# A change to a kernel

A Trainium2 kernel in raw Bass. Each change is traced through the code before it is run; then its result is given, and at the end why.

## The inputs

From the reference program:

~~~python
D_MODEL = 2048
BATCH = 1
SEQ = 512
DEPTH = 1
DEC_BATCH = 8
DEC_SEQ = 8
PAST_LEN = 4096
PAGE_SIZE = 128
POOL_WIDTH = D_MODEL // 2
POOL_WINDOWS = (2, 4, 8, 16)
POOL_GROUPS = len(POOL_WINDOWS)
POOL_GROUP_DIM = POOL_WIDTH // POOL_GROUPS
POOL_BUF = max(POOL_WINDOWS) - 1
LRU_WIDTH = D_MODEL
LRU_BLOCKS = 16
LRU_BLOCK_DIM = LRU_WIDTH // LRU_BLOCKS
CONV_WIDTH = 4
CONV_BUF = CONV_WIDTH - 1
LRU_C = 8.0
IN_COLS = 2 * POOL_WIDTH + 2 * LRU_WIDTH + 2 * D_MODEL
DEEPNORM_ALPHA = (2.0 * DEPTH) ** 0.25
DEEPNORM_BETA = (8.0 * DEPTH) ** -0.25
LN_EPS = 1e-5
kernel_name = "hybrid_pool_rglru_gated_merge_step"
_drawn_inputs = setup_inputs
def setup_inputs(seed: int = 0) -> dict:
    key = jax.random.key(seed)
    ks = jax.random.split(key, 24)
    nrm = lambda k, shape, s: jax.random.normal(k, shape, jnp.float32) * s
    a_base = jax.random.uniform(ks[14], (DEPTH, LRU_WIDTH), jnp.float32, 0.9, 0.999)
    sig = a_base ** (1.0 / LRU_C)
    lru_L = jnp.log(sig) - jnp.log1p(-sig)
    return {
        "x_prompt": nrm(ks[0], (BATCH, SEQ, D_MODEL), 1.0),
        "x_sample": nrm(ks[1], (DEC_BATCH, DEC_SEQ, D_MODEL), 1.0),
        "state_pool": nrm(ks[2], (DEPTH, DEC_BATCH, POOL_BUF, POOL_WIDTH), 1.0),
        "state_conv": nrm(ks[3], (DEPTH, DEC_BATCH, CONV_BUF, LRU_WIDTH), 1.0),
        "state_h": nrm(ks[4], (DEPTH, DEC_BATCH, LRU_WIDTH), 0.5),
        "w_in": nrm(ks[5], (DEPTH, D_MODEL, IN_COLS), D_MODEL ** -0.5),
        "b_merge": nrm(ks[6], (DEPTH, 2, D_MODEL), 0.02),
        "pool_w": nrm(ks[7], (DEPTH, POOL_GROUPS, POOL_GROUP_DIM, POOL_GROUP_DIM), POOL_GROUP_DIM ** -0.5),
        "pool_scale": 1.0 + nrm(ks[8], (DEPTH, POOL_WIDTH), 0.1),
        "conv_w": nrm(ks[9], (DEPTH, CONV_WIDTH, LRU_WIDTH), CONV_WIDTH ** -0.5),
        "conv_b": nrm(ks[10], (DEPTH, LRU_WIDTH), 0.02),
        "lru_wa": nrm(ks[11], (DEPTH, LRU_BLOCKS, LRU_BLOCK_DIM, LRU_BLOCK_DIM), LRU_BLOCK_DIM ** -0.5),
        "lru_ba": nrm(ks[12], (DEPTH, LRU_WIDTH), 0.02),
        "lru_wx": nrm(ks[13], (DEPTH, LRU_BLOCKS, LRU_BLOCK_DIM, LRU_BLOCK_DIM), LRU_BLOCK_DIM ** -0.5),
        "lru_bx": nrm(ks[15], (DEPTH, LRU_WIDTH), 0.02),
        "lru_L": lru_L,
        "w_proj_a": nrm(ks[16], (DEPTH, POOL_WIDTH, D_MODEL), DEEPNORM_BETA * POOL_WIDTH ** -0.5),
        "w_proj_b": nrm(ks[17], (DEPTH, LRU_WIDTH, D_MODEL), DEEPNORM_BETA * LRU_WIDTH ** -0.5),
        "w_out": nrm(ks[18], (DEPTH, D_MODEL, D_MODEL), DEEPNORM_BETA * D_MODEL ** -0.5),
        "ln_g": 1.0 + nrm(ks[19], (DEPTH, D_MODEL), 0.02),
        "ln_b": nrm(ks[20], (DEPTH, D_MODEL), 0.02),
    }
def setup_inputs(seed=0):
    import zlib
    import numpy as np
    out = dict(_drawn_inputs(seed))
    spreads = {}
    factors = {'b_merge': 8.0,
     'pool_scale': 7.027,
     'lru_ba': 8.0,
     'lru_bx': 7.555,
     'ln_g': 2.906,
     'ln_b': 2.87}
    for name, (base, spread) in spreads.items():
        noise = np.random.default_rng([zlib.crc32(name.encode()), seed]).standard_normal(out[name].shape)
        drawn = base * np.exp(spread * noise) if base else spread * noise
        out[name] = __import__('jax').numpy.asarray(drawn.astype(out[name].dtype))
    for name, factor in factors.items():
        out[name] = (out[name] * factor).astype(out[name].dtype)
    return out
~~~

## The kernel

This version passes the check below. Parts that the changes do not touch are left out, as marked.

~~~python
from contextlib import ExitStack
import concourse.bass as bass
from concourse import mybir
P = 128
F32 = mybir.dt.float32
F32R = mybir.dt.float32r
ALU = mybir.AluOpType
ACT = mybir.ActivationFunctionType
ds = bass.ds
INPUTS = ["x_prompt", "x_sample", "state_pool", "state_conv", "state_h", "w_in", "b_merge", "pool_w",
          "pool_scale", "conv_w", "conv_b", "lru_wa", "lru_ba", "lru_wx", "lru_bx", "lru_L",
          "w_proj_a", "w_proj_b", "w_out", "ln_g", "ln_b"]
def build(nc, a, host, out):
    SEQ, D = a["x_prompt"].shape[1:]
    NSEQ, NEW = a["x_sample"].shape[:2]
    HIST, PW = a["state_pool"].shape[2:]
    CH = a["state_conv"].shape[2]
    TAPS = CH + 1
    GROUPS = a["pool_w"].shape[1]
    GD = PW // GROUPS
    SAMP = NSEQ * NEW
    T = SEQ + SAMP
    TH = T // 2
    DT, PT_ = D // P, PW // P
    BLOCKS = a["lru_wa"].shape[1]
    CK = 4
    RING = 4
    WIDTHS = (2, 4, 8, 16)
    ALPHA = 2.0 ** 0.25
    EPS = 1e-5
    XT = SEQ // P
    PSEG, CSEG = HIST + NEW, CH + NEW
    PEXT = HIST + SEQ + NSEQ * PSEG
    CEXT = CH + SEQ + NSEQ * CSEG
    XE = CEXT - CH
    XEH = XE // 2
    SROWS = 1 + NSEQ
    PROWS, CROWS = HIST + SAMP, CH * SROWS
    COL_UA, COL_GA, COL_UB = 0, PW, 2 * PW
    COL_GB, COL_MA = COL_UB + D, COL_UB + 2 * D
    COL_MB = COL_MA + D
    PER_GATE, PER_POOL, PER_PROJA, PER_LRU, PER_PROJB, PER_OUT = 8, 16, 12, 8, 8, 8
    Q_GATE = 0
    Q_POOL = Q_GATE + DT // 2 * PER_GATE
    Q_PROJA = Q_POOL + GROUPS * PER_POOL
    Q_LRU = Q_PROJA + DT // 2 * PER_PROJA
    Q_PROJB = Q_LRU + BLOCKS * PER_LRU
    Q_OUT = Q_PROJB + DT // 2 * PER_PROJB
    Q_END = Q_OUT + DT // 2 * PER_OUT
    x_prompt = a["x_prompt"][0].rearrange("(t p) d -> t p d", p=P)
    x_sample = a["x_sample"].rearrange("b s d -> (b s) d")
    y_prompt = out[0][0].rearrange("(t p) d -> t p d", p=P)
    y_sample = out[1].rearrange("b s d -> (b s) d")
    w_in, w_pa, w_pb, w_out = a["w_in"][0], a["w_proj_a"][0], a["w_proj_b"][0], a["w_out"][0]
    gate_b_dram = nc.dram_tensor("gate_b_scratch", (DT, P, T), F32, kind="Internal").ap()
    part_a_dram = nc.dram_tensor("part_a_scratch", (DT, P, T), F32, kind="Internal").ap()
    DVE_TILES, POOL_TILES = (0, 1, 2, 4), (3,)
    ROW_STORES = NSEQ + 7
    STORES = 1 + XT + 1
    XBLOCKS = DT // CK
    X_BANKS = XBLOCKS * (XT + 1)
    SETUP_BANKS = X_BANKS + 5
    with ExitStack() as ctx:
        def sem(name):
            return ctx.enter_context(nc.semaphore(name))
        def alloc(stack, name, shape, dt=F32):
            return stack.enter_context(nc.sbuf_tensor(name, shape, dt))
        xh = alloc(ctx, "xh", [P, DT, T], F32R)
        xl = alloc(ctx, "xl", [P, DT, T], F32R)
        weight_raw = alloc(ctx, "weight_raw", [P, RING, CK, P])
        weight_hi = alloc(ctx, "weight_hi", [P, RING, CK, P], F32R)
        weight_lo = alloc(ctx, "weight_lo", [P, RING, CK, P], F32R)
        ident = alloc(ctx, "ident", [P, P])
# ... lines 74 to 85 left out
        CONV_W, CONV_B, LRU_BA, LRU_BX, LRU_L = 0, TAPS * DT, (TAPS + 1) * DT, (TAPS + 2) * DT, (TAPS + 3) * DT
# ... lines 87 to 108 left out
        with ExitStack() as s:
            z = alloc(s, "z", [P, XT + 1, D])
            gamma = alloc(s, "gamma", [P, D])
            beta = alloc(s, "beta", [P, D])
            out_sb = [alloc(s, f"out_sb{i}", [P, T]) for i in range(2)]
            stats = alloc(s, "stats", [P, XT + 1, DT, 6])
            moments = alloc(s, "moments", [P, XT + 1, 2])
            rstd = [alloc(s, f"rstd{i}", [P, XT + 1]) for i in range(4)]
        big = ctx.enter_context(nc.sbuf_tensor("big_region", [P, 2 * DT * T], F32))
        with ExitStack() as s:
            conv_x_hi = alloc(s, "conv_x_hi", [P, CEXT], F32R)
            conv_x_lo = alloc(s, "conv_x_lo", [P, CEXT], F32R)
# ... lines 121 to 143 left out
            alloc(s, "below_merged", [P, 876])
            merged = alloc(s, "merged", [P, T])
            rows_sb = alloc(s, "rows_sb", [P, 3, 4 * P])
        ps = ctx.enter_context(nc.psum_tensor("ps", [P, 8, 512], F32))
        def pair(i, n=TH):
            return ps[:, 2 * i:2 * i + 2, 0:n]
        def halves(ap):
            return ap.rearrange("p (h n) -> p h n", h=2)
        def f32(ap):
            return ap.bitcast(F32)
# ... lines 154 to 164 left out
        weight_hi_ready, weight_lo_ready, chunk_done = sem("weight_hi_ready"), sem("weight_lo_ready"), sem("chunk_done")
# ... lines 166 to 191 left out
        gated_ready, merge_ready, merged_hi, merged_lo = sem("gated_ready"), sem("merge_ready"), sem("merged_hi"), sem("merged_lo")
        rows_turned, rows_ready = sem("rows_turned"), sem("rows_ready")
        z_loaded, moments_ready, shift_ready = sem("z_loaded"), sem("moments_ready"), sem("shift_ready")
        pool_scaled, pool_normed = sem("pool_scaled"), sem("pool_normed")
        out_copied, out_turned, z_added, z_stats = sem("out_copied"), sem("out_turned"), sem("z_added"), sem("z_stats")
        norm_step, root_var, centred, normed = sem("norm_step"), sem("root_var"), sem("centred"), sem("normed")
        stored, rows_stored = sem("stored"), sem("rows_stored")
        block = ctx.enter_context(nc.Block())
        def wait(eng, s, value):
            if isinstance(value, int) and value <= 0:
                return
            eng.wait_ge(s, value)
        def rounds(i, per, q0):
            return i * (per // RING) + q0 // RING
# ... lines 206 to 210 left out
        TURNED_BEFORE = [9, 13, 17] + [X_BANKS] * (PER_GATE - 3)
        SPLIT_BEFORE = [5, 9, 13, 17] + [X_BANKS] * (PER_GATE - 4)
# ... lines 213 to 217 left out
                done = before[q]
                chunk(q)
        PROJB_FIRST = [(m, c) for m in range(2) for c in range(DT // CK - 1)] + [(m, DT // CK - 1) for m in range(2)]
        def store(eng, t):
            if t < XT:
                eng.dma_start(y_prompt[t], z[:, t]).then_inc(stored, 16)
            else:
                eng.dma_start(y_sample, z[0:SAMP, t]).then_inc(stored, 16)
        @block.sync
        def _(sync):
            def tile(w, m, r, j, base=0, rows=D, paired=0):
                w = w[:, base:base + min(w.shape[1] - base, D)].rearrange("k (m n) -> k m n", n=P)
                for k in range(j, j + rows // (CK * P)):
                    if paired and k % 2 and k + 1 < paired:
                        wait(sync, weight_lo_ready, r * RING + (k + 2 - RING))
                    elif not paired or k % 2 or k == 0:
                        wait(sync, weight_lo_ready, r * RING + (k + 1 - RING))
                    sync.dma_start(weight_raw[:, k % RING],
                                   w[(k - j) * CK * P:(k - j + 1) * CK * P, ds(m, 1), :].rearrange("(c p) o n -> p c (o n)", p=P))\
                        .then_inc(raw_landed[k % RING], 16)
            def load_x(c):
                cols = slice(c * CK * P, (c + 1) * CK * P)
                sync.dma_start(x_rows[:, 0:XT, cols], a["x_prompt"][0][:, cols].rearrange("(t p) d -> p t d", p=P)).then_inc(x_landed[c], 16)
                sync.dma_start(x_rows[0:SAMP, XT, cols], x_sample[:, cols]).then_inc(x_landed[c], 16)
            def load_chunk(q):
                c, m = divmod(q, 2)
                wait(sync, weight_lo_ready, q + 1 - RING)
                sync.dma_start(weight_raw[:, q % RING],
                               w_in[c * CK * P:(c + 1) * CK * P, COL_MB + m * P:COL_MB + (m + 1) * P].rearrange("(c p) n -> p c n", p=P))\
                    .then_inc(raw_landed[q % RING], 16)
            def gate(i):
                for m in range(2):
                    tile(w_in, i * 2 + m, rounds(i, PER_GATE, Q_GATE), 4 * m, COL_MB)
            load_x(0)
            for q in range(PER_GATE):
                load_chunk(q)
                if q in (0, 1, 3):
                    load_x(q // 2 + 1 + q % 2)
            sync.dma_start(conv_state[:, :], a["state_conv"][0].rearrange("b s d -> (b s) d")).then_inc(states_landed, 16)
            sync.dma_start(h_state[:, :], a["state_h"][0]).then_inc(states_landed, 16)
            sync.dma_start(pool_state[:, :], a["state_pool"][0].rearrange("b s d -> (b s) d")).then_inc(states_landed, 16)
            sync.dma_start(out[5][0][:, 0:HIST - NEW, :], a["state_pool"][0][:, NEW:, :]).then_inc(stored, 16)
            with sync.Fori(1, DT // 2) as i:
                gate(i)
            with sync.Fori(0, GROUPS) as g:
                for n, part in enumerate((COL_UA, COL_UA + P, COL_GA, COL_GA + P)):
                    tile(w_in, g * (GD // P), rounds(g, PER_POOL, Q_POOL), 4 * n, part)
            with sync.Fori(0, DT // 2) as i:
                for m in range(2):
                    tile(w_in, i * 2 + m, rounds(i, PER_PROJA, Q_PROJA), 4 * m, COL_MA, paired=PER_PROJA)
                for m in range(2):
                    tile(w_pa, i * 2 + m, rounds(i, PER_PROJA, Q_PROJA), 8 + 2 * m, rows=PW, paired=PER_PROJA)
            with sync.Fori(0, BLOCKS) as n:
                tile(w_in, n, rounds(n, PER_LRU, Q_LRU), 0, COL_UB)
                tile(w_in, n, rounds(n, PER_LRU, Q_LRU), 4, COL_GB)
            for j, (m, c) in enumerate(PROJB_FIRST):
                wait(sync, weight_lo_ready, Q_PROJB + j + 1 - RING)
                sync.dma_start(weight_raw[:, j % RING],
                               w_pb[c * CK * P:(c + 1) * CK * P, m * P:(m + 1) * P].rearrange("(c p) n -> p c n", p=P))\
                    .then_inc(raw_landed[j % RING], 16)
            for w, q0, first in ((w_pb, Q_PROJB, 1), (w_out, Q_OUT, 0)):
                with sync.Fori(first, DT // 2) as i:
                    for m in range(2):
                        tile(w, i * 2 + m, rounds(i, 8, q0), 4 * m)
            for n, t in enumerate(DVE_TILES):
                sync.wait_ge(normed, n + 1)
                store(sync, t)
            sync.wait_ge(stored, 16 * STORES)
            sync.wait_ge(rows_stored, 16 * ROW_STORES)
        @block.gpsimd
        def _(pool):
# ... lines 289 to 359 left out
            def merge_inputs(i):
                for m in range(2):
                    wait(pool, merge_ready, i * 2 + (m - 1))
                    pool.wait_ge(params_ready, 1)
                    pool.dma_start(gate_in[m][:, :], gate_b_dram[ds(i * 2 + m, 1)].rearrange("o p n -> (o p) n"))\
                        .then_inc(gate_loaded[m], 16)
                    pool.dma_start(part_in[m][:, :], part_a_dram[ds(i * 2 + m, 1)].rearrange("o p n -> (o p) n"))\
                        .then_inc(gate_loaded[m], 16)
# ... lines 368 to 373 left out
            for b in range(NSEQ):
                src = rows(0, b // per)[b % per * NEW * PT_:(b % per + 1) * NEW * PT_, :]
                pool.dma_start(pool_new[b].rearrange("s j p -> (s j) p"), src).then_inc(rows_stored, 16)
            pool.dma_start(out[2][0].rearrange("b s (j p) -> (b s j) p", p=P), rows(1, 0)[0:HIST * PT_, :]).then_inc(rows_stored, 16)
            pool.dma_start(out[4][0].rearrange("b (j p) -> (b j) p", p=P), rows(1, 1)[0:DT, :]).then_inc(rows_stored, 16)
            pool.dma_start(out[7][0].rearrange("b (j p) -> (b j) p", p=P), rows(1, 2)[0:NSEQ * DT, :]).then_inc(rows_stored, 16)
            pool.dma_start(out[3][0].rearrange("b s (j p) -> (b s j) p", p=P), rows(2, 3)[0:CH * DT, :]).then_inc(rows_stored, 16)
            conv_new = out[6][0].rearrange("b s (j p) -> (b s j) p", p=P)
            for c in range(3):
                pool.dma_start(conv_new[c * P:(c + 1) * P, :], rows(2, c)).then_inc(rows_stored, 16)
            with pool.Fori(2, DT // 2) as i:
                merge_inputs(i)
            pool.wait_ge(chunk_done, Q_OUT)
            for t in range(XT):
                pool.dma_start(z[:, t], x_prompt[t]).then_inc(z_loaded, 16)
            pool.dma_start(z[0:SAMP, XT], x_sample).then_inc(z_loaded, 16)
            pool.dma_start(gamma[:, :], a["ln_g"].partition_broadcast(P)).then_inc(z_loaded, 16)
            pool.dma_start(beta[:, :], a["ln_b"].partition_broadcast(P)).then_inc(z_loaded, 16)
            for n, t in enumerate(POOL_TILES):
                pool.wait_ge(centred, n + 1)
                pool.tensor_tensor(z[:, t], z[:, t], gamma[:, :], ALU.mult).then_inc(pool_scaled, 1)
                pool.wait_ge(pool_scaled, n + 1)
                pool.tensor_tensor(z[:, t], z[:, t], beta[:, :], ALU.add).then_inc(pool_normed, 1)
        @block.scalar
        def _(act):
            def split(r, j):
                act.wait_ge(raw_landed[j % RING], r * 16 + 16 * (j // RING + 1))
                wait(act, chunk_done, r * RING + (j + 1 - RING))
                act.activation(weight_hi[:, j % RING], weight_raw[:, j % RING], ACT.Copy).then_inc(weight_hi_ready, 1)
            def steps(r, per, tail, own, last=False):
                for j in range(per):
                    if not (last and j + 3 >= per):
                        split(r, j + 3)
                    tail(j)
                    own(j)
            act.dma_start(ident[:, :], host["identity"]).then_inc(ident_landed, 16)
            act.dma_start(counts[:, :], host["reciprocals"]).then_inc(consts_landed, 16)
            for row, name in ((CONV_W, "conv_w"), (CONV_B, "conv_b"), (LRU_BA, "lru_ba"), (LRU_BX, "lru_bx"), (LRU_L, "lru_L")):
                v = a[name].rearrange("o (n p) -> (o n) p", p=P) if len(a[name].shape) == 2 else \
                    a[name].rearrange("o k (n p) -> (o k n) p", p=P)
                act.dma_start(chan_rows[row:row + v.shape[0], :], v).then_inc(consts_landed, 16)
            act.dma_start(bias_rows[0:2 * DT, :], a["b_merge"].rearrange("o k (n p) -> (o k n) p", p=P)).then_inc(consts_landed, 16)
            act.dma_start(bias_rows[2 * DT:, :], a["pool_scale"].rearrange("o (n p) -> (o n) p", p=P)).then_inc(consts_landed, 16)
            def round_x(s):
                c, t, n = x_step(s)
                act.wait_ge(setup_turned, s + 1)
                act.activation(xh[:, CK * c:CK * c + CK, t * P:t * P + n],
                               setup_bank(s)[:, 0:CK * n].rearrange("p (k n) -> p k n", n=n), ACT.Copy).then_inc(setup_hi, 1)
            setup_order(round_x, lambda q: split(0, q), SPLIT_BEFORE)
            act.wait_ge(param_step, 1)
# ... lines 424 to 495 left out
                def own(j):
                    if j in (4, 8):
                        m = j // 4 - 1
                        act.wait_ge(chunk_done, r * RING + j)
                        wait(act, part_ready, i * 2 + (m - 1))
                        act.wait_ge(params_ready, 1)
                        act.activation(halves(ma_tanh[m][:, :]), pair(m), ACT.Tanh, bias=gate_col(0, i * 2 + m), scale=0.5)\
                            .then_inc(ma_tanh_ready, 1)
# ... lines 504 to 563 left out
            def merge_round(m):
                act.wait_ge(merge_ready, m + 1)
                act.wait_ge(params_ready, 1)
                act.activation(xh[:, ds(m, 1), :].rearrange("p o n -> p (o n)"), merged[:, :], ACT.Copy, scale=0.5).then_inc(merged_hi, 1)
            def merge_tail(i):
                return lambda j: merge_round(i * 2 + 1) if j == 1 else None
# ... lines 570 to 573 left out
            for b in range(3):
                act.activation(rows_sb[:, b], ps[:, 4 + b], ACT.Copy).then_inc(rows_ready, 1)
            with act.Fori(1, DT // 2) as i:
                proj_b(i, merge_tail(i - 1))
            def out_copy(i, m, r, j):
                act.wait_ge(chunk_done, r * RING + j)
                wait(act, out_turned, i * 2 + (m - 1))
                act.activation(halves(out_sb[m][:, :]), pair(m), ACT.Copy).then_inc(out_copied, 1)
            def out_tail(i, r):
                return lambda j: out_copy(i, 1, r, 0) if j == 0 else None
            def project(i, tail, last=False):
                r = rounds(i, PER_OUT, Q_OUT)
                steps(r, PER_OUT, tail, lambda j: out_copy(i, 0, r, 4) if j == 4 else None, last)
            project(0, merge_tail(DT // 2 - 1))
            with act.Fori(1, DT // 2 - 1) as i:
                project(i, out_tail(i - 1, rounds(i, PER_OUT, Q_OUT)))
            project(DT // 2 - 1, out_tail(DT // 2 - 2, rounds(DT // 2 - 1, PER_OUT, Q_OUT)), last=True)
            out_copy(DT // 2 - 1, 1, Q_END // RING, 0)
            act.wait_ge(norm_step, 2)
            act.activation(rstd[1][:, :], rstd[0][:, :], ACT.Sqrt).then_inc(root_var, 1)
            act.wait_ge(shift_ready, 1)
            for t in POOL_TILES:
                act.activation(z[:, t], z[:, t], ACT.Identity, bias=rstd[3][:, t:t + 1], scale=rstd[2][:, t:t + 1])\
                    .then_inc(centred, 1)
            for n, t in enumerate(POOL_TILES):
                act.wait_ge(pool_normed, n + 1)
                store(act, t)
        @block.vector
        def _(dve):
            def split(r, j):
                dve.wait_ge(weight_hi_ready, r * RING + (j + 1))
                dve.tensor_tensor(weight_lo[:, j % RING], weight_raw[:, j % RING], f32(weight_hi[:, j % RING]),
                                  ALU.subtract).then_inc(weight_lo_ready, 1)
            def steps(r, per, tail, own, last=False):
                for j in range(per):
                    if not (last and j + 3 >= per):
                        split(r, j + 3)
                    tail(j)
                    own(j)
            def rest_x(s):
# ... lines 614 to 616 left out
                dve.tensor_tensor(xl[:, CK * c:CK * c + CK, cols], setup_bank(s)[:, 0:CK * n].rearrange("p (k n) -> p k n", n=n),
                                  f32(xh[:, CK * c:CK * c + CK, cols]), ALU.subtract).then_inc(setup_taken, 1)
            setup_order(rest_x, lambda q: split(0, q), SPLIT_BEFORE)
            dve.wait_ge(setup_turned, X_BANKS + 1)
            src = setup_bank(X_BANKS)
            dve.tensor_copy(chan[:, :], src[:, 0:P])
            dve.tensor_scalar(bias_m[:, :], src[:, P:P + 2 * DT + PT_], 0.5, None, ALU.mult).then_inc(setup_taken, 1)
            count = 0
            def param(ins):
                nonlocal count
                count += 1
# ... lines 628 to 738 left out
            def lru_tail(n):
                X = slice(0, XE)
# ... lines 741 to 784 left out
                def own(j):
                    if j == 4:
                        dve.wait_ge(conv_ext_ready, n + 1)
                        dve.wait_ge(pads_zero, 3)
                        dve.tensor_scalar(conv_x[:, 0:XE], conv_ext[:, 0:XE], chan[:, ds(n + CONV_W, 1)], chan[:, ds(n + CONV_B, 1)],
                                          ALU.mult, ALU.add).then_inc(tap_done[0], 1)
                        for k in range(1, TAPS):
                            dve.wait_ge(tap_done[k - 1], n + 1)
                            dve.scalar_tensor_tensor(out=conv_x[:, 0:XE], in0=conv_ext[:, k:k + XE], scalar=chan[:, ds(n + (CONV_W + k * DT), 1)],
                                                     in1=conv_x[:, 0:XE], op0=ALU.mult, op1=ALU.add).then_inc(tap_done[k], 1)
                    if j == 6:
                        dve.wait_ge(conv_hi, n + 1)
                        dve.tensor_tensor(conv_x_lo[:, 0:XE], conv_x[:, 0:XE], f32(conv_x_hi[:, 0:XE]), ALU.subtract).then_inc(conv_lo, 1)
                        dve.wait_ge(small_hi_ready, n + 1)
                        dve.tensor_tensor(small_lo[:], small_raw[:], f32(small_hi[:]), ALU.subtract).then_inc(small_lo_ready, 1)
# ... lines 800 to 816 left out
            def merge_tail(i, r):
                def tail(j):
                    if j == 0:
                        merge(i, 1, r, 0)
                    if j == 1:
                        merge_rest(i * 2 + 1)
                return tail
            def proj_b(i, tail, merge_at=(4, 5)):
                r = rounds(i, PER_PROJB, Q_PROJB)
                def own(j):
                    if j == merge_at[0]:
                        merge(i, 0, r, j)
                    if j == merge_at[1]:
                        merge_rest(i * 2)
# ... lines 831 to 834 left out
            def residual(i, m):
                tile_ = i * 2 + m
                dve.wait_ge(z_loaded, 16 * (XT + 3))
                dve.wait_ge(out_turned, tile_ + 1)
                zp = z[:, 0:XT, ds(tile_ * P, P)]
                dve.scalar_tensor_tensor(out=zp, in0=zp, scalar=ALPHA, in1=ps[:, 4 + 2 * m].rearrange("p (t n) -> p t n", n=P),
                                         op0=ALU.mult, op1=ALU.add)
                zs = z[0:SAMP, XT, ds(tile_ * P, P)]
                dve.scalar_tensor_tensor(out=zs, in0=zs, scalar=ALPHA, in1=ps[0:SAMP, 5 + 2 * m, 0:P],
                                         op0=ALU.mult, op1=ALU.add).then_inc(z_added, 1)
            def statistics(i, m):
                tile_ = i * 2 + m
                dve.wait_ge(z_added, tile_ + 1)
                for t in range(XT + 1):
                    n = P if t < XT else SAMP
                    ins = dve.bn_stats(stats[0:n, t, ds(tile_, 1), :].rearrange("p o s -> p (o s)"), z[0:n, t, ds(tile_ * P, P)])
                ins.then_inc(z_stats, 1)
            def out_tail(i):
                def tail(j):
                    if j == 2:
                        residual(i, 1)
                    if j == 3:
                        statistics(i, 1)
                return tail
            def project(i, tail, last=False):
                def own(j):
                    if j == 6:
                        residual(i, 0)
                    if j == 7:
                        statistics(i, 0)
                steps(rounds(i, PER_OUT, Q_OUT), PER_OUT, tail, own, last)
            project(0, merge_tail(DT // 2 - 1, Q_OUT // RING))
            with dve.Fori(1, DT // 2 - 1) as i:
                project(i, out_tail(i - 1))
            project(DT // 2 - 1, out_tail(DT // 2 - 2), last=True)
            residual(DT // 2 - 1, 1)
            statistics(DT // 2 - 1, 1)
            dve.wait_ge(z_stats, DT)
            dve.memset(moments[:], 1.0).then_inc(norm_step, 1)
            dve.wait_ge(norm_step, 1)
            for t in range(XT + 1):
                n = P if t < XT else SAMP
                ins = dve.bn_aggr(moments[0:n, t, :], stats[0:n, t].rearrange("p m s -> p (m s)"))
            ins.then_inc(moments_ready, 1)
            dve.wait_ge(moments_ready, 1)
            mean, var = moments[:, :, 0], moments[:, :, 1]
            v, y, y2, t3 = (x[:, :] for x in (rstd[0], rstd[2], rstd[1], rstd[3]))
            dve.tensor_scalar(v, var, EPS, None, ALU.add).then_inc(norm_step, 1)
            dve.wait_ge(root_var, 1)
            norm = 2
            def link(ins):
                nonlocal norm
                norm += 1
                ins.then_inc(norm_step, 1)
                dve.wait_ge(norm_step, norm)
            link(dve.reciprocal(y, y2))
            link(dve.tensor_tensor(t3, y, y, ALU.mult))
            link(dve.tensor_tensor(t3, t3, v, ALU.mult))
            link(dve.tensor_scalar(t3, t3, -0.5, 1.5, ALU.mult, ALU.add))
            link(dve.tensor_tensor(y, y, t3, ALU.mult))
            dve.scalar_tensor_tensor(out=t3, in0=mean, scalar=-1.0, in1=y, op0=ALU.mult, op1=ALU.mult).then_inc(shift_ready, 1)
            for k, t in enumerate(DVE_TILES):
                n = P if t < XT else SAMP
                zt = z[0:n, t]
                link(dve.scalar_tensor_tensor(out=zt, in0=zt, scalar=moments[0:n, t, 0:1], in1=gamma[0:n, :],
                                              op0=ALU.subtract, op1=ALU.mult))
                dve.scalar_tensor_tensor(out=zt, in0=zt, scalar=rstd[2][0:n, t:t + 1], in1=beta[0:n, :],
                                         op0=ALU.mult, op1=ALU.add).then_inc(normed, 1)
        @block.tensor
        def _(pe):
            def products(out_halves, hi, lo, xs_h, xs_l, first, last):
                n = 0
                terms = ((hi, xs_h), (hi, xs_l), (lo, xs_h))
                for w, xs in terms:
                    for h in range(2):
                        ins = pe.matmul(out_halves[h], w, xs[h], start=first and n == 0, stop=last and n == 2)
                    n += 1
                return ins
            def chunk(r, j, p, rhs_h, rhs_l, k0, ks):
                pe.wait_ge(weight_lo_ready, r * RING + (j + 1))
                for c in range(CK):
                    k = k0 + c
                    ins = products([ps[:, 2 * p + h, 0:TH] for h in range(2)], weight_hi[:, j % RING, c, :], weight_lo[:, j % RING, c, :],
                                   [rhs_h[:, k, h * TH:(h + 1) * TH] for h in range(2)],
                                   [rhs_l[:, k, h * TH:(h + 1) * TH] for h in range(2)], k == 0, k == ks - 1)
                ins.then_inc(chunk_done, 1)
            def x_tile(r, j, p):
                for c in range(DT // CK):
# ... lines 923 to 1033 left out
            for b, src, first, c in tiles:
                ins = pe.transpose(ps[:, 4 + b, c * P:(c + 1) * P], src[:, first:first + P], ident[:, :])
            ins.then_inc(rows_turned, 1)
            with pe.Fori(1, DT // 2) as i:
                proj_b(i)
            def turn(i, m):
                pe.wait_ge(out_copied, i * 2 + (m + 1))
                pe.wait_ge(rows_ready, 3)
                wait(pe, z_added, i * 2 + (m - 1))
                for t in range(XT):
                    pe.transpose(ps[:, 4 + 2 * m, t * P:(t + 1) * P], out_sb[m][:, t * P:(t + 1) * P], ident[:, :])
                pe.transpose(ps[0:SAMP, 5 + 2 * m, 0:P], out_sb[m][:, SEQ:T], ident[:, :]).then_inc(out_turned, 1)
            def project(i, before):
                r = rounds(i, PER_OUT, Q_OUT)
                for m in range(2):
                    pe.wait_ge(merge_ready, DT - 1 + m)
                    wait(pe, out_copied, i * 2 + (m - 1))
                    for c in range(DT // CK):
                        pe.wait_ge(merged_lo, (c + 1) * CK)
                        chunk(r, 4 * m + c, m, xh, xl, c * CK, DT)
                        if c == 0 and (m or before is not None):
                            turn(*((i, 0) if m else (before, 1)))
            project(0, None)
            with pe.Fori(1, DT // 2) as i:
                project(i, i - 1)
            turn(DT // 2 - 1, 1)
def kernel(**inputs):
    import numpy as np
    import concourse.bacc as bacc
# ... lines 1063 to 1068 left out
    aps = {n: nc.dram_tensor(n, v.shape, mybir.dt.from_np(v.dtype), kind="ExternalInput").ap() for n, v in arrays.items()}
# ... lines 1070 to 1074 left out
    outs = [nc.dram_tensor(f"out_{i}", s, F32, kind="ExternalOutput").ap() for i, s in enumerate(shapes)]
# ... lines 1076 to 1079 left out
~~~

## The check

Each version is built for the chip and then run in the instruction-level simulator with its race detector on. The run must end, and the outputs must be finite and agree with the reference within bounds. A version can fail by a data race, a semaphore race, a deadlock, NaN or inf, wrong values, a read of memory that it has not written, or a refusal by the build. The simulator fills memory that was never written with NaN and refuses most reads of bytes that still belong to an earlier tile. The race detector takes semaphore waits and drains, with what follows from them, as order. Queue order serves between TensorE's matmuls and transposes, except in the row-tile case below; on another engine it does not order a compute instruction's write after an earlier compute instruction's read, whatever the distance. It also counts as data races, when nothing orders them, two engines on one PSUM bank and 32-partition quadrant, reads included; two matmuls from different row tiles of one tiling mode into one bank and quadrant; and two Pool instructions in which different Q7 cores both read or both write the same 16 partitions, the cores being counted from each operand's start partition. A wait on an engine's compute instruction covers its earlier compute instructions. Most reads of SBUF or PSUM bytes last written under another tensor's name are refused, padding included.

## Change 1, to the kernel above

~~~diff
--- before.py
+++ after.py
@@ -54,9 +54,12 @@
     w_in, w_pa, w_pb, w_out = a["w_in"][0], a["w_proj_a"][0], a["w_proj_b"][0], a["w_out"][0]
     gate_b_dram = nc.dram_tensor("gate_b_scratch", (DT, P, T), F32, kind="Internal").ap()
     part_a_dram = nc.dram_tensor("part_a_scratch", (DT, P, T), F32, kind="Internal").ap()
-    DVE_TILES, POOL_TILES = (0, 1, 2, 4), (3,)
+    EARLY, LATE = range(0, XT // 2), range(XT // 2, XT + 1)
+    TE = len(EARLY) * P
+    TL = T - TE
+    SHIFT_ROWS = 66
     ROW_STORES = NSEQ + 7
-    STORES = 1 + XT + 1
+    STORES = 1 + len(LATE) + 2 * len(EARLY)
     XBLOCKS = DT // CK
     X_BANKS = XBLOCKS * (XT + 1)
     SETUP_BANKS = X_BANKS + 5
@@ -111,9 +114,11 @@
             gamma = alloc(s, "gamma", [P, D])
             beta = alloc(s, "beta", [P, D])
             out_sb = [alloc(s, f"out_sb{i}", [P, T]) for i in range(2)]
+            minus_one = alloc(s, "minus_one", [P, 4])
             stats = alloc(s, "stats", [P, XT + 1, DT, 6])
             moments = alloc(s, "moments", [P, XT + 1, 2])
             rstd = [alloc(s, f"rstd{i}", [P, XT + 1]) for i in range(4)]
+            scale_raw = alloc(s, "scale_raw", [P, D])
         big = ctx.enter_context(nc.sbuf_tensor("big_region", [P, 2 * DT * T], F32))
         with ExitStack() as s:
             conv_x_hi = alloc(s, "conv_x_hi", [P, CEXT], F32R)
@@ -144,6 +149,13 @@
             alloc(s, "below_merged", [P, 876])
             merged = alloc(s, "merged", [P, T])
             rows_sb = alloc(s, "rows_sb", [P, 3, 4 * P])
+        with ExitStack() as s:
+            more_lo = alloc(s, "more_lo", [P, RING, CK, P], F32R)
+            shift_cols = alloc(s, "shift_cols", [P, len(EARLY), SHIFT_ROWS])
+            shift_rows = alloc(s, "shift_rows", [P, len(EARLY), P], F32R)
+            alloc(s, "below_more_hi", [P, (4 * T + 876 + T) - RING * CK * P - len(EARLY) * (SHIFT_ROWS + P)])
+            more_hi = alloc(s, "more_hi", [P, RING, CK, P], F32R)
+            scale_rows = alloc(s, "scale_rows", [P, D], F32R)
         ps = ctx.enter_context(nc.psum_tensor("ps", [P, 8, 512], F32))
         def pair(i, n=TH):
             return ps[:, 2 * i:2 * i + 2, 0:n]
@@ -192,6 +204,9 @@
         gated_ready, merge_ready, merged_hi, merged_lo = sem("gated_ready"), sem("merge_ready"), sem("merged_hi"), sem("merged_lo")
         rows_turned, rows_ready = sem("rows_turned"), sem("rows_ready")
         z_loaded, moments_ready, shift_ready = sem("z_loaded"), sem("moments_ready"), sem("shift_ready")
+        early_done, z_scaled, var_ready, y_ready = sem("early_done"), sem("z_scaled"), sem("var_ready"), sem("y_ready")
+        rows_zero, scale_loaded, scale_hi, scale_lo = sem("rows_zero"), sem("scale_loaded"), sem("scale_hi"), sem("scale_lo")
+        shift_turned, shift_hi, shift_lo, shift_spread = sem("shift_turned"), sem("shift_hi"), sem("shift_lo"), sem("shift_spread")
         pool_scaled, pool_normed = sem("pool_scaled"), sem("pool_normed")
         out_copied, out_turned, z_added, z_stats = sem("out_copied"), sem("out_turned"), sem("z_added"), sem("z_stats")
         norm_step, root_var, centred, normed = sem("norm_step"), sem("root_var"), sem("centred"), sem("normed")
@@ -218,11 +233,6 @@
                 done = before[q]
                 chunk(q)
         PROJB_FIRST = [(m, c) for m in range(2) for c in range(DT // CK - 1)] + [(m, DT // CK - 1) for m in range(2)]
-        def store(eng, t):
-            if t < XT:
-                eng.dma_start(y_prompt[t], z[:, t]).then_inc(stored, 16)
-            else:
-                eng.dma_start(y_sample, z[0:SAMP, t]).then_inc(stored, 16)
         @block.sync
         def _(sync):
             def tile(w, m, r, j, base=0, rows=D, paired=0):
@@ -279,9 +289,13 @@
                 with sync.Fori(first, DT // 2) as i:
                     for m in range(2):
                         tile(w, i * 2 + m, rounds(i, 8, q0), 4 * m)
-            for n, t in enumerate(DVE_TILES):
+            for n, t in enumerate(LATE[:-1]):
                 sync.wait_ge(normed, n + 1)
-                store(sync, t)
+                sync.dma_start(y_prompt[t], z[:, t]).then_inc(stored, 16)
+            for n in range(2 * len(EARLY)):
+                t, cols = n // 2, slice(n % 2 * D // 2, (n % 2 + 1) * D // 2)
+                sync.wait_ge(y_ready, n + 1)
+                sync.dma_start(y_prompt[t][:, cols], z[:, t, cols]).then_inc(stored, 16)
             sync.wait_ge(stored, 16 * STORES)
             sync.wait_ge(rows_stored, 16 * ROW_STORES)
         @block.gpsimd
@@ -384,22 +398,28 @@
             with pool.Fori(2, DT // 2) as i:
                 merge_inputs(i)
             pool.wait_ge(chunk_done, Q_OUT)
+            pool.memset(scale_raw[0:SHIFT_ROWS, :], 0.0).then_inc(rows_zero, 1)
             for t in range(XT):
                 pool.dma_start(z[:, t], x_prompt[t]).then_inc(z_loaded, 16)
             pool.dma_start(z[0:SAMP, XT], x_sample).then_inc(z_loaded, 16)
             pool.dma_start(gamma[:, :], a["ln_g"].partition_broadcast(P)).then_inc(z_loaded, 16)
             pool.dma_start(beta[:, :], a["ln_b"].partition_broadcast(P)).then_inc(z_loaded, 16)
-            for n, t in enumerate(POOL_TILES):
-                pool.wait_ge(centred, n + 1)
-                pool.tensor_tensor(z[:, t], z[:, t], gamma[:, :], ALU.mult).then_inc(pool_scaled, 1)
-                pool.wait_ge(pool_scaled, n + 1)
-                pool.tensor_tensor(z[:, t], z[:, t], beta[:, :], ALU.add).then_inc(pool_normed, 1)
+            pool.wait_ge(rows_zero, 1)
+            for row in range(0, SHIFT_ROWS, 32):
+                pool.dma_start(scale_raw[row:row + 1, :], a["ln_g"]).then_inc(scale_loaded, 16)
+                pool.dma_start(scale_raw[row + 1:row + 2, :], a["ln_b"]).then_inc(scale_loaded, 16)
+            pool.wait_ge(centred, 1)
+            zs = z[0:SAMP, XT]
+            pool.tensor_tensor(zs, zs, gamma[0:SAMP, :], ALU.mult).then_inc(pool_scaled, 1)
+            pool.wait_ge(pool_scaled, 1)
+            pool.tensor_tensor(zs, zs, beta[0:SAMP, :], ALU.add).then_inc(pool_normed, 1)
         @block.scalar
         def _(act):
-            def split(r, j):
+            def split(r, j, hi=weight_hi):
                 act.wait_ge(raw_landed[j % RING], r * 16 + 16 * (j // RING + 1))
-                wait(act, chunk_done, r * RING + (j + 1 - RING))
-                act.activation(weight_hi[:, j % RING], weight_raw[:, j % RING], ACT.Copy).then_inc(weight_hi_ready, 1)
+                if hi is weight_hi:
+                    wait(act, chunk_done, r * RING + (j + 1 - RING))
+                act.activation(hi[:, j % RING], weight_raw[:, j % RING], ACT.Copy).then_inc(weight_hi_ready, 1)
             def steps(r, per, tail, own, last=False):
                 for j in range(per):
                     if not (last and j + 3 >= per):
@@ -581,28 +601,48 @@
                 act.activation(halves(out_sb[m][:, :]), pair(m), ACT.Copy).then_inc(out_copied, 1)
             def out_tail(i, r):
                 return lambda j: out_copy(i, 1, r, 0) if j == 0 else None
-            def project(i, tail, last=False):
+            def project(i, tail):
                 r = rounds(i, PER_OUT, Q_OUT)
-                steps(r, PER_OUT, tail, lambda j: out_copy(i, 0, r, 4) if j == 4 else None, last)
+                steps(r, PER_OUT, tail, lambda j: out_copy(i, 0, r, 4) if j == 4 else None)
             project(0, merge_tail(DT // 2 - 1))
+            act.wait_ge(scale_loaded, 16 * 6)
+            act.activation(scale_rows[0:SHIFT_ROWS, :], scale_raw[0:SHIFT_ROWS, :], ACT.Copy).then_inc(scale_hi, 1)
             with act.Fori(1, DT // 2 - 1) as i:
                 project(i, out_tail(i - 1, rounds(i, PER_OUT, Q_OUT)))
-            project(DT // 2 - 1, out_tail(DT // 2 - 2, rounds(DT // 2 - 1, PER_OUT, Q_OUT)), last=True)
-            out_copy(DT // 2 - 1, 1, Q_END // RING, 0)
-            act.wait_ge(norm_step, 2)
-            act.activation(rstd[1][:, :], rstd[0][:, :], ACT.Sqrt).then_inc(root_var, 1)
+            r = Q_END // RING - 2
+            split(r, RING - 1)
+            out_copy(DT // 2 - 2, 1, r, 0)
+            act.wait_ge(rows_stored, 16 * ROW_STORES)
+            for j in range(RING, PER_OUT):
+                split(r, j, more_hi)
+            for m in range(2):
+                act.wait_ge(chunk_done, r * RING + 4 * (m + 1))
+                act.wait_ge(out_turned, DT - 1 + m)
+                act.activation(out_sb[m][:, TE:T], ps[:, 2 * m, 0:TL], ACT.Copy).then_inc(out_copied, 1)
+            def deviation(n):
+                act.wait_ge(var_ready, n)
+                tiles = LATE if n == 1 else EARLY
+                sl = slice(tiles[0], tiles[-1] + 1)
+                act.activation(rstd[1][:, sl], rstd[0][:, sl], ACT.Sqrt).then_inc(root_var, 1)
+            def early_copy(m):
+                act.wait_ge(early_done, m + 1)
+                act.activation(out_sb[m][:, 0:TE], ps[:, 2 * m + 1, 0:TE], ACT.Copy).then_inc(out_copied, 1)
+            deviation(1)
+            early_copy(0)
             act.wait_ge(shift_ready, 1)
-            for t in POOL_TILES:
-                act.activation(z[:, t], z[:, t], ACT.Identity, bias=rstd[3][:, t:t + 1], scale=rstd[2][:, t:t + 1])\
-                    .then_inc(centred, 1)
-            for n, t in enumerate(POOL_TILES):
-                act.wait_ge(pool_normed, n + 1)
-                store(act, t)
+            act.activation(z[0:SAMP, XT], z[0:SAMP, XT], ACT.Identity, bias=rstd[3][0:SAMP, XT:XT + 1],
+                           scale=rstd[2][0:SAMP, XT:XT + 1]).then_inc(centred, 1)
+            early_copy(1)
+            deviation(2)
+            act.wait_ge(shift_turned, 1)
+            act.activation(shift_rows[0:SHIFT_ROWS, :, :].rearrange("p t n -> p (t n)"), ps[0:SHIFT_ROWS, 0, 0:TE], ACT.Copy).then_inc(shift_hi, 1)
+            act.wait_ge(pool_normed, 1)
+            act.dma_start(y_sample, z[0:SAMP, XT]).then_inc(stored, 16)
         @block.vector
         def _(dve):
-            def split(r, j):
+            def split(r, j, hi=weight_hi, lo=weight_lo):
                 dve.wait_ge(weight_hi_ready, r * RING + (j + 1))
-                dve.tensor_tensor(weight_lo[:, j % RING], weight_raw[:, j % RING], f32(weight_hi[:, j % RING]),
+                dve.tensor_tensor(lo[:, j % RING], weight_raw[:, j % RING], f32(hi[:, j % RING]),
                                   ALU.subtract).then_inc(weight_lo_ready, 1)
             def steps(r, per, tail, own, last=False):
                 for j in range(per):
@@ -856,50 +896,111 @@
                     if j == 3:
                         statistics(i, 1)
                 return tail
-            def project(i, tail, last=False):
+            def project(i, tail):
                 def own(j):
                     if j == 6:
                         residual(i, 0)
                     if j == 7:
                         statistics(i, 0)
-                steps(rounds(i, PER_OUT, Q_OUT), PER_OUT, tail, own, last)
+                steps(rounds(i, PER_OUT, Q_OUT), PER_OUT, tail, own)
             project(0, merge_tail(DT // 2 - 1, Q_OUT // RING))
+            dve.wait_ge(scale_hi, 1)
+            low = slice(32, 34)
+            dve.tensor_tensor(scale_rows[low, :], scale_raw[low, :], f32(scale_rows[low, :]), ALU.subtract).then_inc(scale_lo, 1)
+            dve.memset(minus_one[:], -1.0)
+            dve.memset(shift_cols[:], 0.0).then_inc(rows_zero, 1)
+            dve.wait_ge(rows_zero, 2)
+            dve.memset(shift_cols[:, :, 1:34:32], 1.0).then_inc(rows_zero, 1)
+            dve.memset(moments[:], 1.0).then_inc(rows_zero, 1)
             with dve.Fori(1, DT // 2 - 1) as i:
                 project(i, out_tail(i - 1))
-            project(DT // 2 - 1, out_tail(DT // 2 - 2), last=True)
-            residual(DT // 2 - 1, 1)
-            statistics(DT // 2 - 1, 1)
-            dve.wait_ge(z_stats, DT)
-            dve.memset(moments[:], 1.0).then_inc(norm_step, 1)
-            dve.wait_ge(norm_step, 1)
-            for t in range(XT + 1):
-                n = P if t < XT else SAMP
-                ins = dve.bn_aggr(moments[0:n, t, :], stats[0:n, t].rearrange("p m s -> p (m s)"))
-            ins.then_inc(moments_ready, 1)
-            dve.wait_ge(moments_ready, 1)
-            mean, var = moments[:, :, 0], moments[:, :, 1]
-            v, y, y2, t3 = (x[:, :] for x in (rstd[0], rstd[2], rstd[1], rstd[3]))
-            dve.tensor_scalar(v, var, EPS, None, ALU.add).then_inc(norm_step, 1)
-            dve.wait_ge(root_var, 1)
-            norm = 2
+            def scaled(tiles, cols):
+                for t in tiles:
+                    ins = dve.tensor_tensor(z[:, t, cols], z[:, t, cols], gamma[:, cols], ALU.mult)
+                ins.then_inc(z_scaled, 1)
+            def part_residual(n, m, tiles):
+                cols = slice((DT - 2 + m) * P, (DT - 1 + m) * P)
+                dve.wait_ge(out_turned, n)
+                full = [t for t in tiles if t < XT]
+                zp = z[:, full[0]:full[-1] + 1, cols]
+                ins = dve.scalar_tensor_tensor(out=zp, in0=zp, scalar=ALPHA,
+                                               in1=ps[:, 4 + 2 * m, full[0] * P:(full[-1] + 1) * P].rearrange("p (t n) -> p t n", n=P),
+                                               op0=ALU.mult, op1=ALU.add)
+                if XT in tiles:
+                    zs = z[0:SAMP, XT, cols]
+                    ins = dve.scalar_tensor_tensor(out=zs, in0=zs, scalar=ALPHA, in1=ps[0:SAMP, 5 + 2 * m, 0:P],
+                                                   op0=ALU.mult, op1=ALU.add)
+                ins.then_inc(z_added, 1)
+                dve.wait_ge(z_added, n)
+                for t in tiles:
+                    rows = P if t < XT else SAMP
+                    ins = dve.bn_stats(stats[0:rows, t, DT - 2 + m, :], z[0:rows, t, cols])
+                ins.then_inc(z_stats, 1)
+            def deviations(n, tiles):
+                nonlocal_ = slice(tiles[0], tiles[-1] + 1)
+                dve.wait_ge(z_stats, DT + 2 * (n - 1))
+                dve.wait_ge(rows_zero, 4)
+                for t in tiles:
+                    rows = P if t < XT else SAMP
+                    ins = dve.bn_aggr(moments[0:rows, t, :], stats[0:rows, t].rearrange("p m s -> p (m s)"))
+                ins.then_inc(moments_ready, 1)
+                dve.wait_ge(moments_ready, n)
+                v, y, y2, t3 = (x[:, nonlocal_] for x in (rstd[0], rstd[2], rstd[1], rstd[3]))
+                dve.tensor_scalar(v, moments[:, nonlocal_, 1], EPS, None, ALU.add).then_inc(var_ready, 1)
+                dve.wait_ge(root_var, n)
+                link(dve.reciprocal(y, y2))
+                link(dve.tensor_tensor(t3, y, y, ALU.mult))
+                link(dve.tensor_tensor(t3, t3, v, ALU.mult))
+                link(dve.tensor_scalar(t3, t3, -0.5, 1.5, ALU.mult, ALU.add))
+                link(dve.tensor_tensor(y, y, t3, ALU.mult))
+            norm = 0
             def link(ins):
                 nonlocal norm
                 norm += 1
                 ins.then_inc(norm_step, 1)
                 dve.wait_ge(norm_step, norm)
-            link(dve.reciprocal(y, y2))
-            link(dve.tensor_tensor(t3, y, y, ALU.mult))
-            link(dve.tensor_tensor(t3, t3, v, ALU.mult))
-            link(dve.tensor_scalar(t3, t3, -0.5, 1.5, ALU.mult, ALU.add))
-            link(dve.tensor_tensor(y, y, t3, ALU.mult))
-            dve.scalar_tensor_tensor(out=t3, in0=mean, scalar=-1.0, in1=y, op0=ALU.mult, op1=ALU.mult).then_inc(shift_ready, 1)
-            for k, t in enumerate(DVE_TILES):
-                n = P if t < XT else SAMP
-                zt = z[0:n, t]
-                link(dve.scalar_tensor_tensor(out=zt, in0=zt, scalar=moments[0:n, t, 0:1], in1=gamma[0:n, :],
+            r = Q_END // RING - 2
+            split(r, RING - 1)
+            split(r, RING, more_hi, more_lo)
+            residual(DT // 2 - 2, 1)
+            split(r, RING + 1, more_hi, more_lo)
+            statistics(DT // 2 - 2, 1)
+            split(r, RING + 2, more_hi, more_lo)
+            split(r, RING + 3, more_hi, more_lo)
+            dve.wait_ge(z_stats, DT - 2)
+            scaled(EARLY, slice(0, (DT - 2) * P))
+            for m in range(2):
+                part_residual(DT - 1 + m, m, LATE)
+            deviations(1, LATE)
+            dve.scalar_tensor_tensor(out=rstd[3][:, XT:XT + 1], in0=moments[:, XT:XT + 1, 0], scalar=-1.0, in1=rstd[2][:, XT:XT + 1],
+                                     op0=ALU.mult, op1=ALU.mult).then_inc(shift_ready, 1)
+            def normalise(t):
+                zt = z[:, t]
+                link(dve.scalar_tensor_tensor(out=zt, in0=zt, scalar=moments[:, t, 0:1], in1=gamma[:, :],
                                               op0=ALU.subtract, op1=ALU.mult))
-                dve.scalar_tensor_tensor(out=zt, in0=zt, scalar=rstd[2][0:n, t:t + 1], in1=beta[0:n, :],
+                dve.scalar_tensor_tensor(out=zt, in0=zt, scalar=rstd[2][:, t:t + 1], in1=beta[:, :],
                                          op0=ALU.mult, op1=ALU.add).then_inc(normed, 1)
+            normalise(LATE[0])
+            part_residual(DT + 1, 0, EARLY)
+            normalise(LATE[1])
+            part_residual(DT + 2, 1, EARLY)
+            deviations(2, EARLY)
+            for t in EARLY:
+                ins = dve.tensor_scalar(shift_cols[:, t, 0:65:32], minus_one[:, 0:3], moments[:, t, 0:1], rstd[2][:, t:t + 1],
+                                        ALU.mult, ALU.mult)
+            ins.then_inc(shift_spread, 1)
+            dve.wait_ge(z_stats, DT + 2)
+            scaled(EARLY, slice((DT - 2) * P, D))
+            dve.wait_ge(shift_hi, 1)
+            dve.tensor_tensor(shift_rows[64:66, :, :].rearrange("p t n -> p (t n)"), ps[64:66, 0, 0:TE],
+                              f32(shift_rows[64:66, :, :].rearrange("p t n -> p (t n)")), ALU.subtract).then_inc(shift_lo, 1)
+            dve.wait_ge(z_scaled, 2)
+            for n in range(2 * len(EARLY)):
+                t, cols = n // 2, slice(n % 2 * D // 2, (n % 2 + 1) * D // 2)
+                dve.wait_ge(shift_spread, 2 + n)
+                dve.scalar_tensor_tensor(out=z[:, t, cols].rearrange("p (b n) -> p b n", b=2), in0=z[:, t, cols].rearrange("p (b n) -> p b n", b=2),
+                                         scalar=rstd[2][:, t:t + 1], in1=ps[:, 2 * n:2 * n + 2, :], op0=ALU.mult, op1=ALU.add)\
+                    .then_inc(y_ready, 1)
         @block.tensor
         def _(pe):
             def products(out_halves, hi, lo, xs_h, xs_l, first, last):
@@ -1054,9 +1155,60 @@
                         if c == 0 and (m or before is not None):
                             turn(*((i, 0) if m else (before, 1)))
             project(0, None)
-            with pe.Fori(1, DT // 2) as i:
+            with pe.Fori(1, DT // 2 - 1) as i:
                 project(i, i - 1)
-            turn(DT // 2 - 1, 1)
+            def part_turn(n, m, tiles):
+                pe.wait_ge(out_copied, n)
+                pe.wait_ge(z_added, n - 2)
+                for t in tiles:
+                    if t < XT:
+                        ins = pe.transpose(ps[:, 4 + 2 * m, t * P:(t + 1) * P], out_sb[m][:, t * P:(t + 1) * P], ident[:, :])
+                    else:
+                        ins = pe.transpose(ps[0:SAMP, 5 + 2 * m, 0:P], out_sb[m][:, SEQ:T], ident[:, :])
+                ins.then_inc(out_turned, 1)
+            def part_chunk(j, bank, tokens):
+                hi, lo = (weight_hi, weight_lo) if j < RING else (more_hi, more_lo)
+                c = j % RING
+                for kk in range(CK):
+                    k = c * CK + kk
+                    for n, (w, x) in enumerate(((hi, xh), (hi, xl), (lo, xh))):
+                        ins = pe.matmul(ps[:, bank, 0:tokens.stop - tokens.start], w[:, c, kk, :], x[:, k, tokens],
+                                        start=k == 0 and n == 0, stop=k == DT - 1 and n == 2)
+                return ins
+            r = Q_END // RING - 2
+            for j in range(PER_OUT):
+                m = j // RING
+                if j % RING == 0:
+                    pe.wait_ge(out_copied, DT - 3 + m)
+                pe.wait_ge(weight_lo_ready, r * RING + (j + 1))
+                part_chunk(j, 2 * m, slice(TE, T)).then_inc(chunk_done, 1)
+                if j == 0:
+                    turn(DT // 2 - 2, 1)
+                if j == RING:
+                    part_turn(DT - 1, 0, LATE)
+            for j in range(PER_OUT):
+                m = j // RING
+                ins = part_chunk(j, 2 * m + 1, slice(0, TE))
+                if j % RING == RING - 1:
+                    ins.then_inc(early_done, 1)
+                if j == 0:
+                    part_turn(DT, 1, LATE)
+                if j == RING:
+                    part_turn(DT + 1, 0, EARLY)
+            part_turn(DT + 2, 1, EARLY)
+            pe.wait_ge(shift_spread, 1)
+            for t in EARLY:
+                ins = pe.transpose(ps[0:SHIFT_ROWS, 0, t * P:(t + 1) * P], shift_cols[:, t, :], ident[:, :])
+            ins.then_inc(shift_turned, 1)
+            pe.wait_ge(shift_lo, 1)
+            pe.wait_ge(scale_lo, 1)
+            pe.wait_ge(z_added, DT + 2)
+            for t in EARLY:
+                for b in range(D // 512):
+                    ins = pe.matmul(ps[:, t * (D // 512) + b, :], shift_rows[0:SHIFT_ROWS, t, :], scale_rows[0:SHIFT_ROWS, b * 512:(b + 1) * 512],
+                                    start=True, stop=True)
+                    if b % 2:
+                        ins.then_inc(shift_spread, 1)
 def kernel(**inputs):
     import numpy as np
     import concourse.bacc as bacc
~~~

### Trace

1. The hunks, in order.
 - Constants: `EARLY`=0,1; `LATE`=2,3,4; TE=256; TL=320; `STORES`=1+3+4=8.
 - First overlay: `minus_one` (16 B) and `scale_raw` (8192 B) join z, gamma, beta, out_sb and stats.
 - New overlay: `more_lo`, `shift_cols`, `shift_rows`, padding, `more_hi`, `scale_rows`.
 - New semaphores; `store` removed.
 - Sync stores: prompt tiles 2 and 3, then four half tiles of tiles 0 and 1.
 - Pool: a memset of `scale_raw`, six row DMAs, and the sample tile's scale and shift.
 - ACT: last project unrolled, with `more_hi` splits, copies per token part, and two `deviation` calls.
 - DVE: last project unrolled, residuals, statistics and deviations per part, `scaled`, and a final add from PSUM.
 - PE: last project unrolled as LATE then EARLY chunks, `part_turn`, the shift transposes, and matmuls into banks 0 to 7.

2. Stores. Sync queues one `state_pool` copy, two LATE tiles and four halves, and ACT queues the sample tile: 8 DMAs, 128 counts, equal to `16 * STORES`. This count agrees.

3. Overlay of `big_region`. z 40960, gamma and beta 16384, out_sb 4608, minus_one 16, stats 1920, moments 40, rstd 80 and scale_raw 8192 make 72200 B, inside big's 73728 B. The Pool memset of `scale_raw` follows `pool.wait_ge(chunk_done, Q_OUT)`, so the old readers on PE are finished.

4. Who writes `scale_raw` before ACT reads it? The memset covers rows 0:66 and the DMAs put gamma and beta in rows 0/1, 32/33 and 64/65 after `pool.wait_ge(rows_zero, 1)`. DVE's own rows_zero increments come after `scale_hi`, hence after `scale_loaded`, so only the memset can meet that wait. ACT waits for 96 = 16*6. Six DMAs share one semaphore, but the wait is for their full total, as the Trainium skill requires of DMA completion. The new bytes are written under their own name.

5. `more_hi` over `rows_sb`. The padding subtracts to 4T+876+T = 3756 elements, the place after merged if the left-out allocations match the expression (partly left out, not guessed). ACT writes `more_hi` only after `act.wait_ge(rows_stored, 16 * ROW_STORES)`; 8+4+3=15 stores, which agrees with NSEQ+7. `more_lo` is written by DVE after `statistics` waits on z_added, which cover its earlier merge reads.

6. Chunk numbers. Q_END = 64+64+96+128+64+64 = 480, so r = 120-2 = 118 and the last project starts at chunk 472. The loop ends with project(6), whose j=7 split is 464+10 = 474, relative chunk 2. `split(r, RING - 1)` makes 3, and the four `more_hi` splits make 4 to 7. No gap and no repeat. For j=4, raw_landed needs 118*16+32 = 1920, the 120th load of slot 0.

7. Counts at the entry of the unrolled tail. In ACT, project(0) copies tile 0, and projects 1 to 6 copy tiles 1 to 12. `out_copy(DT // 2 - 2, 1, r, 0)` copies tile 13, making out_copied 14. Its wait on out_turned is 6*2+0 = 12, which PE reaches: project(6) does turn(5,1) and turn(6,0), making out_turned 13.

8. PE in the tail. j=0 waits for out_copied DT-3 = 13 and weight_lo_ready 473, runs chunk 472, then `turn(DT // 2 - 2, 1)` waits for out_copied 14 and raises out_turned to 14. j=1 to 3 need weight_lo up to 476. j=4 waits for out_copied 14, runs its chunk (weight_lo 477 from `more_lo`), then calls `part_turn(DT - 1, 0, LATE)`, whose first line is `pe.wait_ge(out_copied, n)` with n=15. So PE needs the fifteenth copy.

9. Can ACT make that fifteenth copy? After the splits, for m=0, ACT waits for chunk_done 472+4 = 476, which PE gives at j=3. Next comes `act.wait_ge(out_turned, DT - 1 + m)`, which asks for 15. Out_turned stands at 14: tiles 0 to 13 have turned once each. The question is whether anything else raises it. The printed increments of out_turned are in `turn` and `part_turn`; the next in PE's queue is the `part_turn` of step 8, which increments only after its own wait for out_copied 15. Out_copied goes to 15 only by the activation behind this ACT wait.

10. The count is checked against the old code, as an off-by-one is easy. The old `out_copy` for tile 14 had i=7, m=0 and `wait(act, out_turned, i * 2 + (m - 1))`, which is 13: tile 12's turn, the last reader of out_sb[0]. The new line asks for 15 there and 16 for m=1, two more than buffer reuse needs. The loop counter adds no hidden turn: project(0, None) turns only tile 0 at m=1, `Fori(1, DT // 2 - 1)` gives i=1 to 6 with two turns each, then the explicit turn: 1+12+1 = 14. The cycle holds: ACT waits for out_turned 15, PE waits for out_copied 15.

11. Could another engine break it? DVE after its splits does `residual(6, 1)` (out_turned 14, met), `statistics`, `scaled(EARLY, ...)` and then `part_residual(15, 0, LATE)`, which waits for out_turned 15 as well. Pool waits for `centred`, and sync for `normed`. None of them increments either semaphore.

12. The remaining places. `shift_cols` columns 0, 32, 64 take -mean*rstd and 1 and 33 take 1.0; with scale rows hi, lo, hi this sums to shift*gamma+beta. The in-place lo rows start at partitions 32 and 64, each with its inputs in one quadrant. The final matmuls use banks t*4+b from 0 to 7, after `pe.wait_ge(z_added, DT + 2)`, the out_copied 18 of the last `part_turn`, and shift_lo. shift_spread goes 1 by DVE, then 2 to 5 by PE, matching `2 + n`. Nothing here fails on the printed lines, and none of it is reached.

13. Weighing. The circular wait between ACT's `DT - 1 + m` and PE's `part_turn(DT - 1, 0, LATE)` is certain on every schedule, since both queues are in order here and no other increment exists. No earlier access examined lacks an ordering wait and no new operand looks illegal. The forecast is a run that stops with ACT, PE, DVE, Pool and sync all waiting.

Verdict before the run: it deadlocks (chance of passing: 3 in 100).

### Result

The version deadlocked.

~~~text
DeadlockException: Deadlock detected!
simulate(): machine quiescent with 18 timeline(s) still parked — deadlock:
  core 0 I-1925: parked on SemWait { wait: SyncWait { sync_type: semaphore, id: 202, ant_name: Some("out_turned"), wait_mode: sem_ge_imm, wait_value: Some(15), wait_reg: None }, receive_overhead_ns: 8 }
  core 0 I-3090: parked on SemWait { wait: SyncWait { sync_type: semaphore, id: 202, ant_name: Some("out_turned"), wait_mode: sem_ge_imm, wait_value: Some(15), wait_reg: None }, receive_overhead_ns: 7 }
  core 0 I-642: parked on SemWait { wait: SyncWait { sync_type: semaphore, id: 208, ant_name: Some("normed"), wait_mode: sem_ge_imm, wait_value: Some(1), wait_reg: None }, receive_overhead_ns: 0 }
[cut]
~~~

## Trying a fix

Steps 9 and 10 found it. The two lines parked on `out_turned` at 15 fit ACT's `DT - 1 + m` at m=0 and DVE's `part_residual(DT - 1, ...)`. Only ACT's line is wrong: reusing `out_sb[m]` needs 13 and 14, so `DT - 3 + m`.

~~~diff
--- before.py
+++ after.py
@@ -618,5 +618,5 @@
             for m in range(2):
                 act.wait_ge(chunk_done, r * RING + 4 * (m + 1))
-                act.wait_ge(out_turned, DT - 1 + m)
+                act.wait_ge(out_turned, DT - 3 + m)
                 act.activation(out_sb[m][:, TE:T], ps[:, 2 * m, 0:TL], ACT.Copy).then_inc(out_copied, 1)
             def deviation(n):
~~~

Counts 13 and 14 come from the turns of tiles 12 and 13, neither of which needs a later copy, so `out_copied` can reach 15 and 16. They still hold each buffer until its last reader is done. Copies 17 and 18 then follow `early_done`. The risk is the rest of the tail, behind the cycle and never run so far: bank sharing and the final matmuls. Its printed waits appear to close. Chance of passing: 82 in 100.

The patched version passed the check.

The run confirms that targets 13 and 14 break the cycle, and that the rest of the tail, never reached before, also passes; the patched version was not run on a chip. The patch cures the fault: ACT can now make the fifteenth copy, and each buffer still waits for its last reader. It gives up no overlap and no part of the change. The printed lines show no second place to mend.

## Why change 1 failed

The deciding rule comes from the code: a wait must be reachable without the waiter's own later increment. Before the change the target came from `i * 2 + (m - 1)`, one formula for every trip, which kept the reuse distance of two tiles. A chip would hang too (not run); the Trainium skill's page on debugging hangs names unsatisfiable semaphore waits as a cause.

The trace in hindsight. The forecast was right, and for the real cause. Step 9 decided it, with the counts of steps 7 and 8 and the old target in step 10; all recount correctly. Two steps are false. Step 11: "DVE after its splits does `residual(6, 1)`"; `residual(DT // 2 - 2, 1)` stands after the second of five splits, and `statistics` after the third. The cycle does not depend on that order. Step 12: "none of it is reached"; DVE's memset of 1.0 into columns 1 and 33 of `shift_cols` and its subtraction into rows 32 and 33 of `scale_rows` stand before its loop, so they ran before the deadlock. The rest of that step, apart from the hi rows of `scale_rows`, which ACT wrote before its loop, lies behind the cycle. Step 5's place of `more_hi` rested partly on left-out allocations; the patched version keeps those lines and passes the simulator's check, which does not speak for a chip.

To carry over. When a loop's last trip is unrolled and its counted waits are rewritten with constants, recompute each buffer-reuse target from the last reader of the bytes to be overwritten, then check that the count can be reached before the instruction which the wait guards.
